# A change to a kernel

A Trainium2 kernel in raw Bass. Each change is traced through the code before it is run; then its result is given, and at the end why.

## The inputs

From the reference program:

~~~python
D_MODEL = 1024
BATCH = 1
SEQ = 256
DEPTH = 1
M_HEADS = 4
M_DQK = 128
M_DV = 128
M_CHUNK = 64
CONV_W = 4
F_HEADS = 8
F_DH = 64
Q_BLOCK = 128
N_EXPERTS = 32
TOP_K = 4
D_FF = D_MODEL
SWIGLU_ALPHA = 1.702
SWIGLU_LIMIT = 7.0
MOE_BLOCK = 256
DN_ALPHA = (2.0 * DEPTH) ** 0.25
DN_BETA = (8.0 * DEPTH) ** -0.25
LN_EPS = 1e-5
M_W = M_HEADS * M_DV
F_W = F_HEADS * F_DH
MQK_W = 2 * M_HEADS * M_DQK
MQK_OFF = 0
MV_OFF = MQK_OFF + MQK_W
MO_OFF = MV_OFF + M_W
MI_OFF = MO_OFF + M_W
MF_OFF = MI_OFF + M_HEADS
FQ_OFF = MF_OFF + M_HEADS
FK_OFF = FQ_OFF + F_W
FV_OFF = FK_OFF + F_W
FF_OFF = FV_OFF + F_W
GM_OFF = FF_OFF + F_HEADS
GF_OFF = GM_OFF + D_MODEL
IN_COLS = GF_OFF + D_MODEL
SPLIT_IDX = (MV_OFF, MO_OFF, MI_OFF, MF_OFF, FQ_OFF, FK_OFF, FV_OFF, FF_OFF, GM_OFF, GF_OFF)
kernel_name = "hybrid_mlstm_fox_moe_deepnorm"
_drawn_inputs = setup_inputs
def setup_inputs(seed: int = 0) -> dict:
    key = jax.random.key(seed)
    ks = jax.random.split(key, 20)
    L, D, E, F = DEPTH, D_MODEL, N_EXPERTS, D_FF
    def nrm(k, shape, scale):
        return jax.random.normal(k, shape, jnp.float32) * scale
    col_scale = np.ones((IN_COLS,), np.float32)
    col_scale[MV_OFF:MV_OFF + M_W] = DN_BETA
    col_scale[FV_OFF:FV_OFF + F_W] = DN_BETA
    b_off = np.zeros((IN_COLS,), np.float32)
    b_off[MF_OFF:MF_OFF + M_HEADS] = np.linspace(3.0, 6.0, M_HEADS)
    b_off[FF_OFF:FF_OFF + F_HEADS] = np.linspace(1.0, 5.0, F_HEADS)
    x = nrm(ks[0], (BATCH, SEQ, D), 1.0)
    w_in = nrm(ks[1], (L, D, IN_COLS), D ** -0.5) * jnp.asarray(col_scale)
    b_in = nrm(ks[2], (L, IN_COLS), 0.02) + jnp.asarray(b_off)
    m_conv_w = nrm(ks[3], (L, CONV_W, MQK_W), CONV_W ** -0.5)
    m_conv_b = nrm(ks[4], (L, MQK_W), 0.02)
    m_norm_g = 1.0 + nrm(ks[5], (L, M_W), 0.02)
    w_bm = nrm(ks[6], (L, M_W, D), DN_BETA * M_W ** -0.5)
    w_bf = nrm(ks[7], (L, F_W, D), DN_BETA * F_W ** -0.5)
    w_o = nrm(ks[8], (L, D, D), DN_BETA * D ** -0.5)
    ln1_g = 1.0 + nrm(ks[9], (L, D), 0.02)
    ln1_b = nrm(ks[10], (L, D), 0.02)
    w_router = nrm(ks[11], (L, D, E), D ** -0.5)
    b_router = nrm(ks[12], (L, E), 0.01)
    w_gu = nrm(ks[13], (L, E, D, 2 * F), DN_BETA * D ** -0.5)
    b_gu = nrm(ks[14], (L, E, 2 * F), 0.02)
    w_dn = nrm(ks[15], (L, E, F, D), DN_BETA * F ** -0.5)
    b_dn = nrm(ks[16], (L, E, D), 0.02)
    ln2_g = 1.0 + nrm(ks[17], (L, D), 0.02)
    ln2_b = nrm(ks[18], (L, D), 0.02)
    return {"x": x, "w_in": w_in, "b_in": b_in, "m_conv_w": m_conv_w, "m_conv_b": m_conv_b,
            "m_norm_g": m_norm_g, "w_bm": w_bm, "w_bf": w_bf, "w_o": w_o,
            "ln1_g": ln1_g, "ln1_b": ln1_b, "w_router": w_router, "b_router": b_router,
            "w_gu": w_gu, "b_gu": b_gu, "w_dn": w_dn, "b_dn": b_dn,
            "ln2_g": ln2_g, "ln2_b": ln2_b}
def setup_inputs(seed=0):
    import zlib
    import numpy as np
    out = dict(_drawn_inputs(seed))
    spreads = {}
    factors = {'m_conv_b': 8.0,
     'm_norm_g': 31.057,
     'b_router': 6.943,
     'b_gu': 8.0,
     'b_dn': 6.31,
     'ln2_g': 23.808,
     'ln2_b': 24.01,
     'w_bf': 3.361}
    for name, (base, spread) in spreads.items():
        noise = np.random.default_rng([zlib.crc32(name.encode()), seed]).standard_normal(out[name].shape)
        drawn = base * np.exp(spread * noise) if base else spread * noise
        out[name] = __import__('jax').numpy.asarray(drawn.astype(out[name].dtype))
    for name, factor in factors.items():
        out[name] = (out[name] * factor).astype(out[name].dtype)
    return out
~~~

## The kernel

This version passes the check below. Parts that the changes do not touch are left out, as marked.

~~~python
from contextlib import ExitStack
import concourse.bass as bass
# ... lines 3 to 8 stand in the diff
ACT = mybir.ActivationFunctionType
AX = mybir.AxisListType
P = 128
D = 1024
T = 256
TT = T // P
KC = D // P
M_HEADS, M_D = 4, 128
F_HEADS, F_D = 8, 64
# ... lines 18 to 27 left out
NEG = -1e30
# ... lines 29 to 42 stand in the diff
    ["N0", "V0"], ["B2", "V1"], ["N1", "V2"], ["B3", "V3"], ["N2"], ["N3"], [], [], [], [], [], [],
]
PARAM_ROWS = dict(mqk=0, mo=8, fq=12, fk=16, gm=20, gf=28, cw=36, cb=68, ng=76)
N_PARAM = 80
def build(nc, x, w_in, b_in, m_conv_w, m_conv_b, m_norm_g, w_bm, w_bf, w_o, ln1_g, ln1_b,
          w_router, b_router, w_gu, b_gu, w_dn, b_dn, ln2_g, ln2_b, out):
    with ExitStack() as ctx:
        def sb(name, shape, dt=F32):
            return ctx.enter_context(nc.sbuf_tensor(name, shape, dt))
# ... lines 52 to 68 stand in the diff
        maskT = sb("maskT", [P, P], BF16)
        maskS = sb("maskS", [P, P], BF16)
        identb = sb("identb", [P, P], BF16)
        ones_b = sb("ones_b", [P, P], BF16)
        below = sb("below", [P, P], BF16)
        upto3 = sb("upto3", [32, 3, 32], BF16)
        start64 = sb("start64", [32, 32], BF16)
# ... lines 76 to 88 stand in the diff
        fkz = fk_words.rearrange("p (b t) -> p b t", t=T)
        ln_g, ln_b = fk_words[:, 0:D], fk_words[:, D:2 * D]
        moe_at = at[0]
# ... lines 92 to 97 stand in the diff
        sel = take(F_HEADS * P).rearrange("p (h m) -> p h m", m=P)
# ... lines 99 to 109 stand in the diff
        param_raw = d_words[0:N_PARAM, 0:P]
        tmp_rows = d_words[0:64, 512:512 + 4 * T].rearrange("p (k t) -> p k t", t=T)
        hml_words = take(1024)
# ... lines 113 to 119 stand in the diff
        negmax = small[:, 0:32]
# ... lines 121 to 124 left out
        hrstd = small[:, 144:152]
# ... lines 126 to 129 left out
        colT = take(TT * 64).rearrange("p (a r) -> p a r", a=TT)
        em = take(8).rearrange("p (a h) -> p a h", a=TT)
        assert at[0] <= ARENA, at[0]
        at[0] = moe_at
# ... lines 134 to 143 left out
        at[0] = route_at
# ... lines 145 to 174 left out
        expert_row = sb("expert_row", [1, ITEMS], I32)
        items_end = sb("items_end", [1, E], I32)
        last_item = sb("last_item", [1, E], I32)
        x_in = sem("x_in"); wg_in = sem("wg_in"); par_in = sem("par_in"); gb_in = sem("gb_in")
# ... lines 179 to 196 stand in the diff
        hf_sb = sem("hf_sb"); dec_sb = sem("dec_sb"); ptm_sb = sem("ptm_sb"); num_sb = sem("num_sb")
        hvar = sem("hvar"); hstd = sem("hstd"); hn_sb = sem("hn_sb"); gates_sig = sem("gates_sig"); hm_sb = sem("hm_sb")
        y_sb = sem("y_sb"); var1 = sem("var1"); std1 = sem("std1"); h1_sb = sem("h1_sb")
        hT_v = sem("hT_v"); hT_a = sem("hT_a"); lgmax = sem("lgmax"); gexp_sb = sem("gexp_sb")
        mask_sb = sem("mask_sb"); nb_sb = sem("nb_sb"); gpg_sb = sem("gpg_sb"); gpgT_sb = sem("gpgT_sb"); own_sb = sem("own_sb")
        tables = sem("tables")
        v_chain = sem("v_chain"); a_chain = sem("a_chain")
        pick_sb = sem("pick_sb"); gated_sb = sem("gated_sb"); selb_sb = sem("selb_sb")
        glu_sb = sem("glu_sb"); sig_sb = sem("sig_sb"); act_sb = sem("act_sb"); moe_v = sem("moe_v")
        xg_sb = sem("xg_sb"); actT_sb = sem("actT_sb"); gatedT_sb = sem("gatedT_sb"); ydn_sb = sem("ydn_sb")
        var2 = sem("var2"); std2 = sem("std2"); fin_sb = sem("fin_sb")
        def chunks(w):
            return w.rearrange("(c p) n -> p c n", p=P)
        def rows(v):
            return v.rearrange("(r p) -> r p", p=P)
        win = w_in[0]
        bin_ = b_in[0]
        block = ctx.enter_context(nc.Block())
        @block.sync
# ... lines 216 to 221 stand in the diff
                sp.dma_start(gbias[dst:dst + n, :], bin_[src:src + n].rearrange("(p a) -> p a", a=1)).then_inc(gb_in, 16)
            for name, src in (("mqk", bin_[MQK:MQK + 1024]), ("mo", bin_[MO:MO + 512]), ("fq", bin_[FQ:FQ + 1024]),
                              ("gm", bin_[GM:GM + 2048]), ("cw", m_conv_w[0].rearrange("j n -> (j n)")),
                              ("cb", m_conv_b[0]), ("ng", m_norm_g[0])):
# ... lines 226 to 243 stand in the diff
            for tt in range(TT):
                sp.dma_start(vm[:, tt, :, 0:M_D], bin_[MV:MV + 512].rearrange("(a h d) -> a h d", a=1, h=M_HEADS)
# ... lines 246 to 265 stand in the diff
                        w_gu[0][bass.ds(e, 1), k * P:(k + 1) * P, :].rearrange("a p n -> p (a n)")
                    sp.dma_start(slot[k], src).then_inc(slot_in[k], 16)
                else:
                    f0 = (k - GU_SLOTS) * 2 * P
# ... lines 270 to 280 stand in the diff
                for k in range(RING):
                    sp.wait_ge(released, last * RING + (k + 1))
                    load_slot(k, e)
            sp.wait_ge(h1_sb, 2 * TT)
            sp.dma_start(ln_g, ln2_g[0:1, :].to_broadcast([P, D])).then_inc(ln2_in, 16)
            sp.dma_start(ln_b, ln2_b[0:1, :].to_broadcast([P, D])).then_inc(ln2_in, 16)
            for tt in range(TT):
                sp.wait_ge(fin_sb, tt + 1)
                sp.dma_start(out[0, tt * P:(tt + 1) * P, :], h[:, tt, :]).then_inc(out_done, 16)
# ... lines 290 to 293 left out
            def link(ins):
                count[0] += 1
                ins.then_inc(pool_chain, 1)
                pool.wait_ge(pool_chain, count[0])
# ... lines 298 to 353 left out
        def _(pe):
# ... lines 355 to 361 left out
            pe.wait_ge(consts, 1)
            pe.wait_ge(x_in, 16 * TT)
# ... lines 364 to 406 stand in the diff
                    pe.wait_ge(proj_sb, 12)
                    pe.wait_ge(rows_sb, 1)
                    pe.wait_ge(consts, 2)
                    pe.wait_ge(col_sb, 1)
# ... lines 411 to 453 left out
            def numerators(hd):
# ... lines 455 to 462 left out
                pe.matmul(o[:, T:T + M_D + 1], w[:, P:T], vm[:, 0, hd, :], start=True, stop=False)
                pe.matmul(o[:, T:T + M_D + 1], w[:, T:T + P], vm[:, 1, hd, :], start=False, stop=True).then_inc(N_ps, 1)
            kinds = {"S": scores, "T": turn, "V": values, "B": decay, "N": numerators}
# ... lines 466 to 504 stand in the diff
                for g in range(2):
# ... lines 506 to 609 left out
        def _(sc):
            count = [0]
            def link(ins):
# ... lines 613 to 631 stand in the diff
                if b >= 2:
# ... lines 633 to 643 stand in the diff
                sc.wait_ge(max_sb, u + 1)
                if u >= 2:
                    sc.wait_ge(T_ps, u - 1)
                for j in range(len(heads)):
                    last = sc.activation(pr[:, u % 2, j * n:(j + 1) * n], bank[2 + u % 2][:, j * n:(j + 1) * n], ACT.Exp,
                                         bias=negmax[:, 4 * u + j:4 * u + j + 1],
                                         accum_out=rsum[:, 4 * u + j:4 * u + j + 1])
                last.then_inc(exp_sb, 1)
            def decay_exp(hd):
                sc.wait_ge(B_ps, hd + 1)
                if hd >= 2:
                    sc.wait_ge(ptm_sb, hd - 1)
# ... lines 656 to 672 stand in the diff
            for tt in range(TT):
                sc.wait_ge(hT_ps, 2 * tt + 2)
                sc.copy(hT[:, 4:8, tt * P:(tt + 1) * P], bank[5 + 2 * tt][:, :].rearrange("p (c t) -> p c t", t=P)).then_inc(hT_a, 1)
            for tt in range(TT):
                sc.wait_ge(lgmax, tt + 1)
                sc.activation(gexp[:, tt, :], lg[:, tt, :], ACT.Exp, bias=ntop[:, tt:tt + 1]).then_inc(gexp_sb, 1)
# ... lines 679 to 684 left out
            with sc.Fori(0, n) as i:
# ... lines 686 to 690 left out
                sc.copy(gatedT, bank[1][:, 0:T].rearrange("p (a t) -> p a t", a=TT)).then_inc(gatedT_sb, 1)
                sc.wait_ge(released, i * RING + RING)
                sc.copy(ydn, bank[2][:, :]).then_inc(ydn_sb, 1)
            sc.wait_ge(var2, 1)
            sc.activation(lrstd, lrstd, ACT.Sqrt).then_inc(std2, 1)
        @block.vector
        def _(v):
            count = [0]
            def link(ins):
# ... lines 700 to 726 stand in the diff
                    v.wait_ge(qk_sb, b - 1)
                cw = PARAM_ROWS["cw"]
                u, o = upad[:, b % 2, :], cv[:, b % 2, :]
# ... lines 730 to 737 left out
            def silu(b):
                v.wait_ge(csig, b + 1)
                v.scalar_tensor_tensor(out=qk[:, b, :], in0=cv[:, b % 2, :], scalar=1.0 if b < 4 else M_D ** -0.5,
# ... lines 741 to 770 stand in the diff
                v.wait_ge(S_ps, u + 1)
                link(v.tensor_reduce(negmax[:, 4 * u:4 * u + k],
                                     bank[2 + u % 2][:, :].rearrange("p (k n) -> p k n", k=k), AX.X, ALU.max))
                v.tensor_scalar(negmax[:, 4 * u:4 * u + k], negmax[:, 4 * u:4 * u + k], -1.0, None, ALU.mult).then_inc(max_sb, 1)
# ... lines 775 to 818 left out
            dest = [mo[:, b, :] for b in range(4)] + [gm[:, b, :] for b in range(8)] + [gf[:, b, :] for b in range(8)]
            pcol = [8 + b for b in range(4)] + [20 + b for b in range(8)] + [28 + b for b in range(8)]
# ... lines 821 to 830 stand in the diff
                    link(v.reciprocal(hrstd, hrstd))
                    for tt in range(TT):
                        for hd in range(M_HEADS):
                            j = tt * M_HEADS + hd
# ... lines 835 to 853 stand in the diff
# ... lines 854 to 856 left out
            for tt in range(TT):
                for j in range(2):
                    v.wait_ge(mix_ps, 2 * tt + j + 1)
# ... lines 860 to 993 left out
~~~

## The check

Each version is built for the chip and then run in the instruction-level simulator with its race detector on. The run must end, and the outputs must be finite and agree with the reference within bounds. A version can fail by a data race, a semaphore race, a deadlock, NaN or inf, wrong values, a read of memory that it has not written, or a refusal by the build. The simulator fills memory that was never written with NaN and refuses most reads of bytes that still belong to an earlier tile.

## Change 1, to the kernel above

~~~diff
--- before.py
+++ after.py
@@ -3,6 +3,7 @@
 from concourse import mybir
 F32 = mybir.dt.float32
 BF16 = mybir.dt.bfloat16
+F32R = mybir.dt.float32r
 I32 = mybir.dt.int32
 U32 = mybir.dt.uint32
 ALU = mybir.AluOpType
@@ -29,14 +30,30 @@
 MQK, MV, MO, MI, MF, FQ, FK, FV, FF, GM, GF = 0, 1024, 1536, 2048, 2052, 2056, 2568, 3080, 3592, 3600, 4624
 GROUPS = [MQK, MQK + 512, MV, FQ, FK, FV, MO, GM, GM + 512, GF, GF + 512]
 TOKEN_MAJOR = {2, 5}
-REGION = [0, 1, 2, 3, 4, 5, 0, 1, 2, 3, 0, 4, 5, 1, 2]
 W_BM, W_BF, W_O0, W_O1 = 11, 12, 13, 14
+RAW_REGIONS = 3
 REGIONS = 6
 RWORDS = KC * 512
 ARENA = 21660
 SLOT_WORDS = 2 * D_FF
 RING = 2 * REGIONS
 GU_SLOTS = KC
+SPLITS = 4
+TAIL = ["Y0", "Y1", "Y2", "O0", "Y3", "O1", "Y4", "O2", "Y5", "O3", "Y6", "Y7", "O4", "O5", "O6", "O7"]
+TAIL_AT = 4 * len(GROUPS)
+N_SPLIT = TAIL_AT + len(TAIL)
+BLOCK_UNIT, BLOCK_BANK = [], []
+for _g in range(len(GROUPS)):
+    if _g in TOKEN_MAJOR:
+        BLOCK_UNIT += [4 * _g + 3] * TT
+        BLOCK_BANK += [6, 7]
+    else:
+        BLOCK_UNIT += [4 * _g + q for q in range(4)]
+        BLOCK_BANK += [0, 1, 0, 1]
+def tail_unit(name):
+    return TAIL_AT + TAIL.index(name)
+def last_unit(n):
+    return 4 * n + 3 if n < 11 else tail_unit({W_BM: "Y7", W_BF: "Y7", W_O0: "O3", W_O1: "O7"}[n])
 UNITS = [(1, [2 * u, 2 * u + 1]) for u in range(4)] + [(0, [0, 1, 2, 3]), (0, [4, 5, 6, 7])]
 STEPS = [
     ["S0"], ["S1"], ["T0", "S2"], ["T1", "S3"], ["T2", "S4"], ["T3", "S5"], ["T4", "B0"], ["T5", "B1"],
@@ -52,17 +69,45 @@
         def sem(name):
             return ctx.enter_context(nc.semaphore(name))
         bank = [ctx.enter_context(nc.psum_tensor(f"bank{b}", [P, 512], F32)) for b in range(8)]
+        with ExitStack() as early:
+            early.enter_context(nc.sbuf_tensor("below_split", [P, RAW_REGIONS * RWORDS], F32))
+            split = early.enter_context(nc.sbuf_tensor("split", [P, (REGIONS - RAW_REGIONS) * RWORDS], F32R))
+            heads_split = early.enter_context(nc.sbuf_tensor("heads_split", [P, 5120], F32R))
         ring = sb("ring", [P, REGIONS * RWORDS])
+        arena = sb("arena", [P, ARENA])
+        at = [0]
+        def parts(words, n, t):
+            w = n * t
+            return [words[:, k * w:(k + 1) * w].rearrange("p (b t) -> p b t", t=t) for k in range(2)]
+        x_hi, x_lo = parts(split[:, 0:2 * KC * T], KC, T)
+        y_hi, y_lo = x_hi, x_lo
+        w_split = [split[:, 2 * KC * T + 2 * KC * P * k:2 * KC * T + 2 * KC * P * (k + 1)] for k in range(SPLITS)]
+        hm_hi, hm_lo = parts(heads_split[:, 0:2048], 4, T)
+        hf_hi, hf_lo = parts(heads_split[:, 3072:5120], 4, T)
         def region(n):
-            r = REGION[n]
-            return ring[:, r * RWORDS:(r + 1) * RWORDS]
-        wblk = [region(n).rearrange("p (c n) -> p c n", n=512) for n in range(11)]
-        wbm_sb = region(W_BM).rearrange("p (c n) -> p c n", n=D)
-        wbf_sb = region(W_BF).rearrange("p (c n) -> p c n", n=D)
-        wo_sb = [region(n).rearrange("p (c n) -> p c n", n=512) for n in (W_O0, W_O1)]
+            at_ = (n % RAW_REGIONS) * RWORDS
+            return ring[:, at_:at_ + RWORDS]
+        def raw_pieces(k):
+            if k < TAIL_AT:
+                g, q = k // 4, k % 4
+                w = region(g).rearrange("p (c n) -> p c n", n=512)
+                return g, [w[:, 2 * q:2 * q + 2, :] if g in TOKEN_MAJOR else w[:, :, q * P:(q + 1) * P]]
+            kind, f = TAIL[k - TAIL_AT][0], int(TAIL[k - TAIL_AT][1])
+            if kind == "Y":
+                return W_BF, [region(n).rearrange("p (c n) -> p c n", n=D)[:, :, f * P:(f + 1) * P] for n in (W_BM, W_BF)]
+            n = W_O0 + f // 4
+            return n, [region(n).rearrange("p (c n) -> p c n", n=D)[:, f % 4, :]]
+        def split_pieces(k, part):
+            w = w_split[k % SPLITS][:, part * KC * P:(part + 1) * KC * P]
+            if k < TAIL_AT and k // 4 in TOKEN_MAJOR:
+                return [w.rearrange("p (c n) -> p c n", n=512)]
+            if k < TAIL_AT:
+                return [w.rearrange("p (c n) -> p c n", n=P)]
+            if TAIL[k - TAIL_AT][0] == "Y":
+                return [w[:, b * 512:(b + 1) * 512].rearrange("p (c n) -> p c n", n=P) for b in range(2)]
+            return [w]
         slot = [ring[:, k * SLOT_WORDS:(k + 1) * SLOT_WORDS] for k in range(RING)]
         h = sb("h", [P, TT, D])
-        hT = sb("hT", [P, KC, T])
         bias3 = sb("bias3", [96, 3 * D], BF16)
         ident = sb("ident", [P, P])
         aident = sb("aident", [P, P])
@@ -76,13 +121,10 @@
         param = sb("param", [P, N_PARAM])
         gbias = sb("gbias", [P, 1])
         wr = sb("wr", [P, KC, E])
-        arena = sb("arena", [P, ARENA])
-        at = [0]
         def take(words):
             at[0] += words
             return arena[:, at[0] - words:at[0]]
         qk = take(2048).rearrange("p (b t) -> p b t", t=T)
-        hmT = qk[:, 0:4, :]
         fqT = take(1024).rearrange("p (b t) -> p b t", t=T)
         hfT = fqT
         fk_words = take(2048)
@@ -92,6 +134,8 @@
         gm = take(2048).rearrange("p (b t) -> p b t", t=T)
         gf = take(2048).rearrange("p (b t) -> p b t", t=T)
         mo = take(1024).rearrange("p (b t) -> p b t", t=T)
+        hmT = mo
+        hT = gf
         moe_end, route_at = at[0], at[0]
         vm = take(TT * M_HEADS * (M_D + 1)).rearrange("p (a h d) -> p a h d", a=TT, h=M_HEADS)
         fv = take(TT * 512).rearrange("p (a n) -> p a n", a=TT)
@@ -99,11 +143,11 @@
         route_end = at[0]
         pt_words = take(6 * 512)
         PT = pt_words.rearrange("p (u n) -> p u n", n=512)
-        yT = pt_words[:, 0:2048].rearrange("p (b t) -> p b t", t=T)
         bias_raw = pt_words[0:96, :]
         p_words = take(1024)
         pr = p_words.rearrange("p (b n) -> p b n", n=512)
         wg = p_words[:, 0:KC * 96].rearrange("p (c n) -> p c n", n=96)
+        ones256 = p_words[0:64, KC * 96:KC * 96 + T]
         d_words = take(4 * 384)
         dec = d_words[:, 0:768].rearrange("p (b n) -> p b n", n=384)
         ptm = d_words[:, 768:1536].rearrange("p (b n) -> p b n", n=384)
@@ -113,7 +157,6 @@
         hml = hml_words.rearrange("p (a h d) -> p a h d", a=TT, h=M_HEADS)
         cv = hml_words[:, 0:512].rearrange("p (b t) -> p b t", t=T)
         sg_c = hml_words[:, 512:1024].rearrange("p (b t) -> p b t", t=T)
-        ones256 = sg_c[0:64, 0, :]
         rowpack, rowM, rowF = take(T), take(T), take(T)
         upad = take(2 * (T + 4)).rearrange("p (b t) -> p b t", b=2)
         small = take(256)
@@ -179,18 +222,20 @@
         bias_in = sem("bias_in"); vb_in = sem("vb_in"); wr_in = sem("wr_in"); br_in = sem("br_in")
         ln1_in = sem("ln1_in"); ln2_in = sem("ln2_in")
         blk_in = [sem(f"blk_in{n}") for n in range(15)]
+        hi_sb = sem("hi_sb"); lo_sb = sem("lo_sb"); unit_used = sem("unit_used")
         slot_in = [sem(f"slot_in{k}") for k in range(RING)]
         out_done = sem("out_done")
         consts = sem("consts"); pool_chain = sem("pool_chain"); wg_zero = sem("wg_zero")
         bias3_done = sem("bias3_done"); iotas = sem("iotas")
         xT_ps = sem("xT_ps"); par_ps = sem("par_ps"); gate_ps = sem("gate_ps"); col_ps = sem("col_ps")
-        proj_ps = sem("proj_ps"); S_ps = sem("S_ps"); T_ps = sem("T_ps"); V_ps = sem("V_ps")
-        B_ps = sem("B_ps"); N_ps = sem("N_ps"); hm_ps = sem("hm_ps"); y_ps = sem("y_ps"); mix_ps = sem("mix_ps")
+        S_ps = sem("S_ps"); T_ps = sem("T_ps"); V_ps = sem("V_ps")
+        B_ps = sem("B_ps"); N_ps = sem("N_ps"); hm_ps = sem("hm_ps"); mix_ps = sem("mix_ps")
         hT_ps = sem("hT_ps"); lg_ps = sem("lg_ps"); cnt_ps = sem("cnt_ps"); end_ps = sem("end_ps")
         gpgT_ps = sem("gpgT_ps"); item_ps = sem("item_ps")
         released = sem("released")
         scat_ps = sem("scat_ps"); xg_ps = sem("xg_ps"); tr_ps = sem("tr_ps"); dn_ps = sem("dn_ps")
-        xT_v = sem("xT_v"); xT_a = sem("xT_a"); par_sb = sem("par_sb"); u_sb = sem("u_sb"); qk_sb = sem("qk_sb")
+        x_hi_sb = sem("x_hi_sb"); x_lo_sb = sem("x_lo_sb"); xT_a = sem("xT_a"); hf_hi_sb = sem("hf_hi_sb")
+        hf_lo_sb = sem("hf_lo_sb"); hm_hi_sb = sem("hm_hi_sb"); hm_lo_sb = sem("hm_lo_sb"); par_sb = sem("par_sb"); u_sb = sem("u_sb"); qk_sb = sem("qk_sb")
         proj_sb = sem("proj_sb"); logexp = sem("logexp"); z_sb = sem("z_sb"); rows_sb = sem("rows_sb")
         col_sb = sem("col_sb"); em_sb = sem("em_sb"); conv_sb = sem("conv_sb"); csig = sem("csig")
         max_sb = sem("max_sb"); exp_sb = sem("exp_sb"); prob_sb = sem("prob_sb"); PT_sb = sem("PT_sb")
@@ -216,6 +261,14 @@
         def _(sp):
             for tt in range(TT):
                 sp.dma_start(h[:, tt, :], x[0, tt * P:(tt + 1) * P, :]).then_inc(x_in, 16)
+            def load_block(n):
+                if n < 11:
+                    sp.dma_start(region(n).rearrange("p (c n) -> p c n", n=512),
+                                 chunks(win[:, GROUPS[n]:GROUPS[n] + 512])).then_inc(blk_in[n], 16)
+                else:
+                    src = {W_BM: w_bm[0], W_BF: w_bf[0], W_O0: w_o[0][0:512, :], W_O1: w_o[0][512:D, :]}[n]
+                    sp.dma_start(region(n).rearrange("p (c n) -> p c n", n=D), chunks(src)).then_inc(blk_in[n], 16)
+            load_block(0)
             sp.wait_ge(wg_zero, 1)
             for dst, src, n in ((0, MF, 4), (32, FF, 8), (64, MI, 4)):
                 sp.dma_start(wg[:, :, dst:dst + n], chunks(win[:, src:src + n])).then_inc(wg_in, 16)
@@ -226,18 +279,8 @@
                 r = PARAM_ROWS[name]
                 src = rows(src)
                 sp.dma_start(param_raw[r:r + src.shape[0], :], src).then_inc(par_in, 16)
-            def load_block(n):
-                if n < 11:
-                    sp.dma_start(wblk[n], chunks(win[:, GROUPS[n]:GROUPS[n] + 512])).then_inc(blk_in[n], 16)
-                elif n == W_BM:
-                    sp.dma_start(wbm_sb, chunks(w_bm[0])).then_inc(blk_in[n], 16)
-                elif n == W_BF:
-                    sp.dma_start(wbf_sb, chunks(w_bf[0])).then_inc(blk_in[n], 16)
-                else:
-                    j = n - W_O0
-                    sp.dma_start(wo_sb[j], chunks(w_o[0][:, j * 512:(j + 1) * 512])).then_inc(blk_in[n], 16)
-            for n in range(2):
-                load_block(n)
+            load_block(1)
+            load_block(2)
             for g in range(3):
                 sp.dma_start(bias_raw[32 * g:32 * g + 32, 0:2 * D], b_gu[0]).then_inc(bias_in, 16)
                 sp.dma_start(bias_raw[32 * g:32 * g + 32, 2 * D:3 * D], b_dn[0]).then_inc(bias_in, 16)
@@ -246,20 +289,16 @@
                              .to_broadcast([P, M_HEADS, M_D])).then_inc(vb_in, 16)
                 sp.dma_start(fv[:, tt, :], bin_[FV:FV + 512].rearrange("(a n) -> a n", a=1)
                              .to_broadcast([P, 512])).then_inc(vb_in, 16)
-            for n in range(2, 6):
+            sp.dma_start(wr[:, :, :], chunks(w_router[0])).then_inc(wr_in, 16)
+            def load_when_split(n):
+                sp.wait_ge(lo_sb, last_unit(n - RAW_REGIONS) + 1)
                 load_block(n)
-            sp.dma_start(wr[:, :, :], chunks(w_router[0])).then_inc(wr_in, 16)
-            done_after = {0: 4, 1: 8, 2: 10, 3: 14, 4: 18, 5: 20, 6: 24, 7: 28, 8: 32, 9: 36, 10: 40}
-            for n in (6, 7, 8, 9, W_BM, W_BF, 10, W_O0, W_O1):
-                before = max(m for m in range(n) if REGION[m] == REGION[n])
-                sp.wait_ge(proj_ps, done_after[before])
-                load_block(n)
-            sp.wait_ge(S_ps, len(UNITS))
-            sp.dma_start(ln_g, ln1_g[0:1, :].to_broadcast([P, D])).then_inc(ln1_in, 16)
-            sp.dma_start(ln_b, ln1_b[0:1, :].to_broadcast([P, D])).then_inc(ln1_in, 16)
+            for n in range(3, W_O1):
+                load_when_split(n)
             sp.wait_ge(N_ps, M_HEADS)
             sp.wait_ge(V_ps, 4)
             sp.dma_start(br, b_router[0:1, :].to_broadcast([P, E])).then_inc(br_in, 16)
+            load_when_split(W_O1)
             def load_slot(k, e):
                 if k < GU_SLOTS:
                     src = w_gu[0, e, k * P:(k + 1) * P, :] if isinstance(e, int) else \
@@ -270,11 +309,19 @@
                     src = chunks(w_dn[0, e, f0:f0 + 2 * P, :]) if isinstance(e, int) else \
                         w_dn[0][bass.ds(e, 1), f0:f0 + 2 * P, :].rearrange("a (c p) n -> p (a c) n", p=P)
                     sp.dma_start(slot[k].rearrange("p (c n) -> p c n", n=D), src).then_inc(slot_in[k], 16)
-            for slots, signal, value in (((6, 7), proj_ps, 36), ((0, 1), proj_ps, 40), ((8, 9, 10, 11), y_ps, KC),
-                                         ((2, 3, 4, 5), mix_ps, 4)):
-                sp.wait_ge(signal, value)
-                for k in slots:
+            for n in (W_BF, W_O0):
+                sp.wait_ge(lo_sb, last_unit(n) + 1)
+                for k in range(2 * (n % RAW_REGIONS), 2 * (n % RAW_REGIONS) + 2):
                     load_slot(k, 0)
+            sp.wait_ge(unit_used, tail_unit("Y7") + 1)
+            sp.dma_start(ln_g, ln1_g[0:1, :].to_broadcast([P, D])).then_inc(ln1_in, 16)
+            sp.dma_start(ln_b, ln1_b[0:1, :].to_broadcast([P, D])).then_inc(ln1_in, 16)
+            sp.wait_ge(lo_sb, N_SPLIT)
+            for k in (4, 5):
+                load_slot(k, 0)
+            sp.wait_ge(mix_ps, 2 * TT)
+            for k in range(2 * RAW_REGIONS, RING):
+                load_slot(k, 0)
             sp.wait_ge(tables, 1)
             with sp.Fori(1, E) as e:
                 last = sp.value_load(last_item[0:1, bass.ds(e - 1, 1)], min_val=0, max_val=MAX_ITEMS - 1)
@@ -364,43 +411,52 @@
             transposes(h, [4, 5, 6, 7], xT_ps)
             pe.wait_ge(par_in, 16 * 7)
             pe.transpose(bank[3][:, 0:N_PARAM], param_raw, ident[0:N_PARAM, 0:N_PARAM]).then_inc(par_ps, 1)
+            def product(out, stationary, moving, start, stop):
+                (s_hi, s_lo), (m_hi, m_lo) = stationary, moving
+                pe.matmul(out, s_hi, m_hi, start=start, stop=False)
+                pe.matmul(out, s_hi, m_lo, start=False, stop=False)
+                return pe.matmul(out, s_lo, m_hi, start=False, stop=stop)
+            state = {"unit": 0}
+            def project(g, q):
+                k = state["unit"]
+                state["unit"] += 1
+                pe.wait_ge(lo_sb, k + 1)
+                w = [split_pieces(k, part)[0] for part in range(2)]
+                if g in TOKEN_MAJOR:
+                    if q == 0 and g > min(TOKEN_MAJOR):
+                        pe.wait_ge(proj_sb, 2)
+                    for tt in range(TT):
+                        for c in range(2):
+                            f = 2 * q + c
+                            last = product(bank[6 + tt][:, :], [x[:, f, tt * P:(tt + 1) * P] for x in (x_hi, x_lo)],
+                                           [p[:, c, :] for p in w], f == 0, f == KC - 1)
+                else:
+                    n = BLOCK_UNIT.index(k)
+                    before = [m for m in range(n) if BLOCK_BANK[m] == BLOCK_BANK[n]]
+                    if before and before[-1] < 8:
+                        pe.wait_ge(u_sb, before[-1] + 1)
+                    elif before:
+                        pe.wait_ge(proj_sb, before[-1] - 7)
+                    for c in range(KC):
+                        last = product(bank[BLOCK_BANK[n]][:, 0:T], [p[:, c, :] for p in w],
+                                       (x_hi[:, c, :], x_lo[:, c, :]), c == 0, c == KC - 1)
+                last.then_inc(unit_used, 1)
+            pe.wait_ge(x_lo_sb, 4)
+            project(0, 0)
+            project(0, 1)
             pe.wait_ge(wg_in, 48)
-            pe.wait_ge(xT_v, 2)
-            pe.wait_ge(xT_a, 2)
+            pe.wait_ge(xT_a, 4)
             for c in range(KC):
                 last = pe.matmul(bank[2][0:96, 0:T], wg[:, c, :], hT[:, c, :], start=(c == 0), stop=(c == KC - 1))
             last.then_inc(gate_ps, 1)
-            state = {"block": 0}
-            def free_bank(n):
-                m = n - 2
-                if 0 <= m < 8:
-                    pe.wait_ge(u_sb, m + 1)
-                elif m >= 8:
-                    pe.wait_ge(proj_sb, m - 7)
-            def project(g, b):
-                n = state["block"]
-                if b == 0:
-                    pe.wait_ge(blk_in[g], 16)
-                free_bank(n)
-                for c in range(KC):
-                    if g in TOKEN_MAJOR:
-                        last = pe.matmul(bank[n % 2][:, :], hT[:, c, b * P:(b + 1) * P], wblk[g][:, c, :],
-                                         start=(c == 0), stop=(c == KC - 1))
-                    else:
-                        last = pe.matmul(bank[n % 2][:, 0:T], wblk[g][:, c, b * P:(b + 1) * P], hT[:, c, :],
-                                         start=(c == 0), stop=(c == KC - 1))
-                last.then_inc(proj_ps, 1)
-                state["block"] += 1
-            for b in range(4):
-                project(0, b)
-            pe.wait_ge(rows_sb, 1)
-            pe.wait_ge(par_sb, 1)
-            for tt in range(TT):
-                last = pe.transpose(bank[3][:, tt * P:(tt + 1) * P], rowpack[:, tt * P:(tt + 1) * P], ident[:, :])
-            last.then_inc(col_ps, 1)
-            for g in range(1, 6):
-                for b in range(2 if g in TOKEN_MAJOR else 4):
-                    project(g, b)
+            for k in range(2, 24):
+                project(k // 4, k % 4)
+                if k == 8:
+                    pe.wait_ge(rows_sb, 1)
+                    pe.wait_ge(par_sb, 1)
+                    for tt in range(TT):
+                        last = pe.transpose(bank[3][:, tt * P:(tt + 1) * P], rowpack[:, tt * P:(tt + 1) * P], ident[:, :])
+                    last.then_inc(col_ps, 1)
             def scores(u):
                 tt, heads = UNITS[u]
                 if u == 0:
@@ -466,39 +522,53 @@
             for k, steps in enumerate(STEPS):
                 for s in steps:
                     kinds[s[0]](int(s[1]))
+                if k == 18:
+                    pe.wait_ge(hn_sb, 1)
+                    for b in range(2):
+                        for j in range(2):
+                            for tt in range(TT):
+                                last = pe.transpose(bank[2 + b][:, (j * TT + tt) * P:(j * TT + tt + 1) * P],
+                                                    hml[:, tt, 2 * b + j, :], ident[:, :])
+                        last.then_inc(hm_ps, 1)
                 project(6 + k // 4, k % 4)
-            pe.wait_ge(hn_sb, 1)
-            for b in range(2):
-                for j in range(2):
-                    for tt in range(TT):
-                        last = pe.transpose(bank[2 + b][:, (j * TT + tt) * P:(j * TT + tt + 1) * P],
-                                            hml[:, tt, 2 * b + j, :], ident[:, :])
-                last.then_inc(hm_ps, 1)
-            for f in range(KC):
+            def branches(f):
+                k = tail_unit(f"Y{f}")
                 if f == 0:
-                    pe.wait_ge(hm_sb, 4)
-                    pe.wait_ge(hf_sb, 4)
+                    pe.wait_ge(hm_lo_sb, 2)
+                    pe.wait_ge(hf_lo_sb, 1)
                     pe.wait_ge(num_sb, 4)
-                    pe.wait_ge(blk_in[W_BM], 16)
-                    pe.wait_ge(blk_in[W_BF], 16)
                 if f >= 2:
                     pe.wait_ge(y_sb, f - 1)
-                for c in range(4):
-                    pe.matmul(bank[4 + f % 2][:, 0:T], wbm_sb[:, c, f * P:(f + 1) * P], hmT[:, c, :],
-                              start=(c == 0), stop=(c == 3))
-                for c in range(4):
-                    last = pe.matmul(bank[6 + f % 2][:, 0:T], wbf_sb[:, c, f * P:(f + 1) * P], hfT[:, c, :],
-                                     start=(c == 0), stop=(c == 3))
-                last.then_inc(y_ps, 1)
+                pe.wait_ge(lo_sb, k + 1)
+                for b, (hi, lo) in enumerate(((hm_hi, hm_lo), (hf_hi, hf_lo))):
+                    w = [split_pieces(k, part)[b] for part in range(2)]
+                    for c in range(4):
+                        last = product(bank[4 + 2 * b + f % 2][:, 0:T], [p[:, c, :] for p in w], (hi[:, c, :], lo[:, c, :]),
+                                       c == 0, c == 3)
+                last.then_inc(unit_used, 1)
+            def mix(c, tt, j):
+                w = [split_pieces(tail_unit(f"O{c}"), part)[0][:, j * 512:(j + 1) * 512] for part in range(2)]
+                return product(bank[2 * tt + j][:, :], [y[:, c, tt * P:(tt + 1) * P] for y in (y_hi, y_lo)], w,
+                               c == 0, c == KC - 1)
+            def mix_both(c):
+                if c == 0:
+                    pe.wait_ge(proj_sb, 32)
+                    pe.wait_ge(hm_sb, 2)
+                pe.wait_ge(lo_sb, tail_unit(f"O{c}") + 1)
+                pe.wait_ge(y_sb, c + 1)
+                for tt in range(TT):
+                    for j in range(2):
+                        last = mix(c, tt, j)
+                last.then_inc(unit_used, 1)
+            for name in TAIL[:-SPLITS]:
+                (branches if name[0] == "Y" else mix_both)(int(name[1]))
             for tt in range(TT):
                 for j in range(2):
-                    if tt == 0:
-                        pe.wait_ge(blk_in[W_O0 + j], 16)
-                    for c in range(KC):
+                    for c in range(KC - SPLITS, KC):
                         if tt == 0 and j == 0:
+                            pe.wait_ge(lo_sb, tail_unit(f"O{c}") + 1)
                             pe.wait_ge(y_sb, c + 1)
-                        last = pe.matmul(bank[2 * tt + j][:, :], yT[:, c, tt * P:(tt + 1) * P], wo_sb[j][:, c, :],
-                                         start=(c == 0), stop=(c == KC - 1))
+                        last = mix(c, tt, j)
                     last.then_inc(mix_ps, 1)
             pe.wait_ge(wr_in, 16)
             for tt in range(TT):
@@ -613,19 +683,34 @@
                 count[0] += 1
                 ins.then_inc(a_chain, 1)
                 sc.wait_ge(a_chain, count[0])
-            for g in (2, 3):
+            def split_high(k):
+                n, pieces = raw_pieces(k)
+                if k in (0, TAIL_AT) or raw_pieces(k - 1)[0] != n:
+                    sc.wait_ge(blk_in[n], 16)
+                    if n == W_BF:
+                        sc.wait_ge(blk_in[W_BM], 16)
+                if k >= SPLITS:
+                    sc.wait_ge(unit_used, k - SPLITS + 1)
+                for src, dst in zip(pieces, split_pieces(k, 0)):
+                    last = sc.copy(dst, src)
+                last.then_inc(hi_sb, 1)
+            for g in range(4):
                 sc.wait_ge(xT_ps, g + 1)
+                sc.copy(x_hi[:, 2 * g:2 * g + 2, :], bank[4 + g][:, :].rearrange("p (c t) -> p c t", t=T)).then_inc(x_hi_sb, 1)
+            for k in range(2):
+                split_high(k)
+            for g in range(4):
+                sc.wait_ge(x_lo_sb, g + 1)
                 sc.copy(hT[:, 2 * g:2 * g + 2, :], bank[4 + g][:, :].rearrange("p (c t) -> p c t", t=T)).then_inc(xT_a, 1)
-            sc.wait_ge(z_sb, 1)
-            link(sc.activation(tmp_rows[:, 2, :], tmp_rows[:, 1, :], ACT.Exp))
-            sc.activation(tmp_rows[:, 1, :], tmp_rows[:, 2, :], ACT.Ln, bias=1.0).then_inc(logexp, 1)
+            for k in range(2, SPLITS):
+                split_high(k)
             def conv_sigmoid(b):
                 sc.wait_ge(conv_sb, b + 1)
                 if b >= 2:
                     sc.wait_ge(qk_sb, b - 1)
                 sc.activation(sg_c[:, b % 2, :], cv[:, b % 2, :], ACT.Sigmoid).then_inc(csig, 1)
             for b in range(8):
-                sc.wait_ge(proj_ps, b + 1)
+                sc.wait_ge(unit_used, b + 1)
                 if b == 0:
                     sc.wait_ge(par_sb, 1)
                     sc.wait_ge(consts, 2)
@@ -633,11 +718,19 @@
                     sc.wait_ge(conv_sb, b - 1)
                 sc.activation(upad[:, b % 2, 3:3 + T], bank[b % 2][:, 0:T], ACT.Identity,
                               bias=param[:, b:b + 1]).then_inc(u_sb, 1)
+                split_high(b + SPLITS)
                 if b >= 1:
                     conv_sigmoid(b - 1)
+                if b == 2:
+                    sc.wait_ge(z_sb, 1)
+                    link(sc.activation(tmp_rows[:, 2, :], tmp_rows[:, 1, :], ACT.Exp))
+                    sc.activation(tmp_rows[:, 1, :], tmp_rows[:, 2, :], ACT.Ln, bias=1.0).then_inc(logexp, 1)
             conv_sigmoid(7)
-            sc.wait_ge(col_sb, 1)
-            sc.activation(em, colT[:, :, 32:36], ACT.Exp).then_inc(em_sb, 1)
+            for k in range(8, 24):
+                split_high(k + SPLITS)
+                if k == 12:
+                    sc.wait_ge(col_sb, 1)
+                    sc.activation(em, colT[:, :, 32:36], ACT.Exp).then_inc(em_sb, 1)
             def softmax_exp(u):
                 tt, heads = UNITS[u]
                 n = (tt + 1) * P
@@ -656,17 +749,36 @@
                 for s, (o, n) in enumerate(((0, T), (T, P))):
                     sc.activation(dec[:, hd % 2, o:o + n], bank[2][:, o:o + n], ACT.Exp,
                                   bias=colT[:, s, hd:hd + 1]).then_inc(dec_sb, 1)
-            for steps in STEPS:
+            def open_gate(g, blocks):
+                sc.wait_ge(proj_sb, blocks)
+                sc.activation(g, g, ACT.Sigmoid).then_inc(gates_sig, 1)
+            for k, steps in enumerate(STEPS):
                 for s in steps:
                     if s[0] == "S":
                         softmax_exp(int(s[1]))
                     if s[0] == "B":
                         decay_exp(int(s[1]))
-            sc.wait_ge(hvar, 1)
-            sc.activation(hrstd, hrstd, ACT.Sqrt).then_inc(hstd, 1)
-            for g, blocks in ((mo, 16), (gm, 24), (gf[:, 0:4, :], 28), (gf[:, 4:8, :], 32)):
-                sc.wait_ge(proj_sb, blocks)
-                sc.activation(g, g, ACT.Sigmoid).then_inc(gates_sig, 1)
+                split_high(24 + k + SPLITS)
+                if k == 12:
+                    open_gate(mo, 16)
+                if k == 13:
+                    open_gate(gm[:, 0:4, :], 24)
+                if k == 14:
+                    sc.wait_ge(hf_sb, 4)
+                    sc.copy(hf_hi, hfT).then_inc(hf_hi_sb, 1)
+                if k == 15:
+                    sc.wait_ge(hvar, 1)
+                    sc.activation(hrstd, hrstd, ACT.Sqrt).then_inc(hstd, 1)
+                if k == 16:
+                    open_gate(gm[:, 4:8, :], 24)
+                if k == 17:
+                    open_gate(gf[:, 0:4, :], 28)
+            for b in range(2):
+                sc.wait_ge(hm_sb, b + 1)
+                sc.copy(hm_hi[:, 2 * b:2 * b + 2, :], hmT[:, 2 * b:2 * b + 2, :]).then_inc(hm_hi_sb, 1)
+            open_gate(gf[:, 4:8, :], 32)
+            for k in range(TAIL_AT + SPLITS, N_SPLIT):
+                split_high(k)
             for tt in range(TT):
                 sc.wait_ge(var1, tt + 1)
                 sc.activation(lrstd[:, tt:tt + 1], lrstd[:, tt:tt + 1], ACT.Sqrt).then_inc(std1, 1)
@@ -700,27 +812,37 @@
                 count[0] += 1
                 ins.then_inc(v_chain, 1)
                 v.wait_ge(v_chain, count[0])
-            for g in (0, 1):
-                v.wait_ge(xT_ps, g + 1)
-                v.tensor_copy(hT[:, 2 * g:2 * g + 2, :], bank[4 + g][:, :].rearrange("p (c t) -> p c t", t=T)).then_inc(xT_v, 1)
+            def split_low(k):
+                v.wait_ge(hi_sb, k + 1)
+                for src, hi, lo in zip(raw_pieces(k)[1], split_pieces(k, 0), split_pieces(k, 1)):
+                    last = v.tensor_tensor(lo, src, hi.bitcast(F32), ALU.subtract)
+                last.then_inc(lo_sb, 1)
+            for g in range(4):
+                v.wait_ge(x_hi_sb, g + 1)
+                v.tensor_tensor(x_lo[:, 2 * g:2 * g + 2, :], bank[4 + g][:, :].rearrange("p (c t) -> p c t", t=T),
+                                x_hi[:, 2 * g:2 * g + 2, :].bitcast(F32), ALU.subtract).then_inc(x_lo_sb, 1)
             v.wait_ge(par_ps, 1)
             v.tensor_copy(param[:, :], bank[3][:, 0:N_PARAM]).then_inc(par_sb, 1)
-            v.wait_ge(gate_ps, 1)
-            v.wait_ge(gb_in, 48)
+            for k in range(SPLITS):
+                split_low(k)
             z, ln1p, logf, gate_in = (tmp_rows[:, k, :] for k in range(4))
-            link(v.tensor_scalar(z, bank[2][0:64, 0:T], gbias[0:64, :], None, ALU.add))
-            v.scalar_tensor_tensor(out=ln1p, in0=z, scalar=-1.0, in1=z, op0=ALU.mult, op1=ALU.min).then_inc(z_sb, 1)
-            v.tensor_scalar(gate_in[0:4, :], bank[2][64:68, 0:T], gbias[64:68, :], None, ALU.add)
-            v.wait_ge(logexp, 1)
-            link(v.scalar_tensor_tensor(out=logf, in0=z, scalar=0.0, in1=ln1p, op0=ALU.min, op1=ALU.subtract))
-            v.wait_ge(consts, 2)
-            link(v.tensor_tensor_scan(z, ones256, logf, 0.0, ALU.mult, ALU.add))
-            link(v.tensor_tensor(rowpack[0:4, :], gate_in[0:4, :], z[0:4, :], ALU.subtract))
-            link(v.tensor_tensor_scan(ln1p[0:4, :], rowpack[0:4, :], rowpack[0:4, :], 0.0, ALU.max, ALU.max))
-            v.tensor_scalar(rowM[0:4, :], ln1p[0:4, :], -1.0, None, ALU.mult)
-            v.scalar_tensor_tensor(out=rowpack[32:36, :], in0=z[0:4, :], scalar=-1.0, in1=ln1p[0:4, :],
-                                   op0=ALU.mult, op1=ALU.subtract)
-            v.tensor_scalar(rowF[0:8, :], z[32:40, :], -1.0, None, ALU.mult).then_inc(rows_sb, 1)
+            def gate_inputs():
+                v.wait_ge(gate_ps, 1)
+                v.wait_ge(gb_in, 48)
+                link(v.tensor_scalar(z, bank[2][0:64, 0:T], gbias[0:64, :], None, ALU.add))
+                v.scalar_tensor_tensor(out=ln1p, in0=z, scalar=-1.0, in1=z, op0=ALU.mult, op1=ALU.min).then_inc(z_sb, 1)
+                v.tensor_scalar(gate_in[0:4, :], bank[2][64:68, 0:T], gbias[64:68, :], None, ALU.add)
+            def gate_rows():
+                v.wait_ge(logexp, 1)
+                link(v.scalar_tensor_tensor(out=logf, in0=z, scalar=0.0, in1=ln1p, op0=ALU.min, op1=ALU.subtract))
+                v.wait_ge(consts, 2)
+                link(v.tensor_tensor_scan(z, ones256, logf, 0.0, ALU.mult, ALU.add))
+                link(v.tensor_tensor(rowpack[0:4, :], gate_in[0:4, :], z[0:4, :], ALU.subtract))
+                link(v.tensor_tensor_scan(ln1p[0:4, :], rowpack[0:4, :], rowpack[0:4, :], 0.0, ALU.max, ALU.max))
+                v.tensor_scalar(rowM[0:4, :], ln1p[0:4, :], -1.0, None, ALU.mult)
+                v.scalar_tensor_tensor(out=rowpack[32:36, :], in0=z[0:4, :], scalar=-1.0, in1=ln1p[0:4, :],
+                                       op0=ALU.mult, op1=ALU.subtract)
+                v.tensor_scalar(rowF[0:8, :], z[32:40, :], -1.0, None, ALU.mult).then_inc(rows_sb, 1)
             def conv(b):
                 v.wait_ge(u_sb, b + 1)
                 if b >= 2:
@@ -741,30 +863,37 @@
                                        in1=sg_c[:, b % 2, :], op0=ALU.mult, op1=ALU.mult).then_inc(qk_sb, 1)
             for b in range(8):
                 conv(b)
-                if b == 4:
-                    v.wait_ge(col_ps, 1)
-                    v.tensor_copy(colT, bank[3][:, 0:TT * P].rearrange("p (a r) -> p a r", a=TT)[:, :, 0:64]).then_inc(col_sb, 1)
+                split_low(b + SPLITS)
+                if b == 1:
+                    gate_inputs()
+                if b == 3:
+                    gate_rows()
                 if b >= 1:
                     silu(b - 1)
             silu(7)
-            v.wait_ge(vb_in, 64)
-            for tt in range(TT):
-                v.wait_ge(proj_ps, 9 + tt)
-                v.tensor_tensor(vm[:, tt, :, 0:M_D], bank[tt % 2][:, :].rearrange("p (h d) -> p h d", h=M_HEADS),
-                                vm[:, tt, :, 0:M_D], ALU.add).then_inc(proj_sb, 1)
-            for b in range(4):
-                v.wait_ge(proj_ps, 11 + b)
-                v.tensor_scalar(fqT[:, b, :], bank[b % 2][:, 0:T], param[:, 12 + b:13 + b], F_D ** -0.5,
-                                ALU.add, ALU.mult).then_inc(proj_sb, 1)
-            for b in range(4):
-                v.wait_ge(proj_ps, 15 + b)
-                for j in range(2):
-                    r = slice(64 * j, 64 * j + 64)
-                    last = v.tensor_scalar(fkz[r, 2 * b + j, :], bank[b % 2][r, 0:T], param[r, 16 + b:17 + b], None, ALU.add)
-                last.then_inc(proj_sb, 1)
-            for tt in range(TT):
-                v.wait_ge(proj_ps, 19 + tt)
-                v.tensor_tensor(fv[:, tt, :], bank[tt % 2][:, :], fv[:, tt, :], ALU.add).then_inc(proj_sb, 1)
+            for k in range(8, 24):
+                v.wait_ge(unit_used, k + 1)
+                split_low(k + SPLITS)
+                if k == 9:
+                    v.wait_ge(col_ps, 1)
+                    v.tensor_copy(colT, bank[3][:, 0:TT * P].rearrange("p (a r) -> p a r", a=TT)[:, :, 0:64]).then_inc(col_sb, 1)
+                b = k % 4
+                if k == 11:
+                    v.wait_ge(vb_in, 64)
+                    for tt in range(TT):
+                        v.tensor_tensor(vm[:, tt, :, 0:M_D], bank[6 + tt][:, :].rearrange("p (h d) -> p h d", h=M_HEADS),
+                                        vm[:, tt, :, 0:M_D], ALU.add).then_inc(proj_sb, 1)
+                elif 12 <= k < 16:
+                    v.tensor_scalar(fqT[:, b, :], bank[b % 2][:, 0:T], param[:, 12 + b:13 + b], F_D ** -0.5,
+                                    ALU.add, ALU.mult).then_inc(proj_sb, 1)
+                elif 16 <= k < 20:
+                    for j in range(2):
+                        r = slice(64 * j, 64 * j + 64)
+                        last = v.tensor_scalar(fkz[r, 2 * b + j, :], bank[b % 2][r, 0:T], param[r, 16 + b:17 + b], None, ALU.add)
+                    last.then_inc(proj_sb, 1)
+                elif k == 23:
+                    for tt in range(TT):
+                        v.tensor_tensor(fv[:, tt, :], bank[6 + tt][:, :], fv[:, tt, :], ALU.add).then_inc(proj_sb, 1)
             def row_max(u):
                 tt, heads = UNITS[u]
                 k = len(heads)
@@ -821,10 +950,10 @@
             for k, steps in enumerate(STEPS):
                 for s in after.get(k, []) + [s for s in steps if s[0] != "B"]:
                     kinds[s[0]](int(s[1]))
-                v.wait_ge(proj_ps, 21 + k)
+                v.wait_ge(unit_used, 24 + k + 1)
                 v.tensor_scalar(dest[k], bank[k % 2][:, 0:T], param[:, pcol[k]:pcol[k] + 1], None, ALU.add).then_inc(proj_sb, 1)
+                split_low(24 + k + SPLITS)
                 if k == 13:
-                    v.wait_ge(proj_sb, 26)
                     v.tensor_scalar(hrstd, hstat.rearrange("p (k s) -> p k s", s=2)[:, :, 1], LN_EPS, None, ALU.add).then_inc(hvar, 1)
                 if k == 15:
                     v.wait_ge(hstd, 1)
@@ -835,19 +964,36 @@
                             last = v.tensor_scalar(hml[:, tt, hd, :], hml[:, tt, hd, :], hstat[:, 2 * j:2 * j + 1],
                                                    hrstd[:, j:j + 1], ALU.subtract, ALU.mult)
                     last.then_inc(hn_sb, 1)
-            v.wait_ge(gates_sig, 1)
-            for hd in range(M_HEADS):
-                v.wait_ge(hm_ps, hd // 2 + 1)
-                ng = PARAM_ROWS["ng"] + hd
-                v.scalar_tensor_tensor(out=hmT[:, hd, :], in0=bank[2 + hd // 2][:, (hd % 2) * T:(hd % 2 + 1) * T],
-                                       scalar=param[:, ng:ng + 1], in1=mo[:, hd, :], op0=ALU.mult, op1=ALU.mult).then_inc(hm_sb, 1)
-            yt = upad.rearrange("p b t -> p (b t)")[:, 0:2 * T].rearrange("p (b t) -> p b t", t=T)
-            for f in range(KC):
-                v.wait_ge(y_ps, f + 1)
-                v.wait_ge(gates_sig, 3 + f // 4)
-                v.tensor_tensor(yT[:, f, :], bank[4 + f % 2][:, 0:T], gm[:, f, :], ALU.mult)
-                link(v.tensor_tensor(yt[:, f % 2, :], bank[6 + f % 2][:, 0:T], gf[:, f, :], ALU.mult))
-                v.tensor_tensor(yT[:, f, :], yT[:, f, :], yt[:, f % 2, :], ALU.add).then_inc(y_sb, 1)
+                if k == 16:
+                    v.wait_ge(hf_hi_sb, 1)
+                    v.tensor_tensor(hf_lo, hfT, hf_hi.bitcast(F32), ALU.subtract).then_inc(hf_lo_sb, 1)
+                if k == 18:
+                    v.wait_ge(gates_sig, 1)
+                    for b in range(2):
+                        v.wait_ge(hm_ps, b + 1)
+                        for hd in (2 * b, 2 * b + 1):
+                            ng = PARAM_ROWS["ng"] + hd
+                            last = v.scalar_tensor_tensor(out=hmT[:, hd, :], in0=bank[2 + b][:, (hd % 2) * T:(hd % 2 + 1) * T],
+                                                          scalar=param[:, ng:ng + 1], in1=mo[:, hd, :],
+                                                          op0=ALU.mult, op1=ALU.mult)
+                        last.then_inc(hm_sb, 1)
+            def merge(f):
+                v.wait_ge(unit_used, tail_unit(f"Y{f}") + 1)
+                v.wait_ge(gates_sig, 5 if f >= 4 else 4)
+                v.tensor_tensor(gm[:, f, :], bank[4 + f % 2][:, 0:T], gm[:, f, :], ALU.mult)
+                link(v.tensor_tensor(gf[:, f, :], bank[6 + f % 2][:, 0:T], gf[:, f, :], ALU.mult))
+                link(v.tensor_tensor(gm[:, f, :], gm[:, f, :], gf[:, f, :], ALU.add))
+                link(v.tensor_copy(y_hi[:, f, :], gm[:, f, :]))
+                v.tensor_tensor(y_lo[:, f, :], gm[:, f, :], y_hi[:, f, :].bitcast(F32), ALU.subtract).then_inc(y_sb, 1)
+            for b in range(2):
+                v.wait_ge(hm_hi_sb, b + 1)
+                v.tensor_tensor(hm_lo[:, 2 * b:2 * b + 2, :], hmT[:, 2 * b:2 * b + 2, :],
+                                hm_hi[:, 2 * b:2 * b + 2, :].bitcast(F32), ALU.subtract).then_inc(hm_lo_sb, 1)
+            for t, name in enumerate(TAIL):
+                if name[0] == "Y":
+                    merge(int(name[1]))
+                if t + SPLITS < len(TAIL):
+                    split_low(TAIL_AT + t + SPLITS)
             def statistics(src, tt):
                 for j in range(2):
                     last = v.bn_stats(bn6[:, 12 * tt + 6 * j:12 * tt + 6 * j + 6], src(j))
~~~

### Trace

1. Hunks, in order.
 - Constants: `REGION` goes. `RAW_REGIONS = 3`, `SPLITS = 4`, `TAIL`, `BLOCK_UNIT` and `BLOCK_BANK` arrive.
 - Allocation: `below_split`, `split` and `heads_split` are allocated and released, then `ring` and `arena` take the same addresses. `x_hi/x_lo`, `w_split`, `hm_hi/lo` and `hf_hi/lo` are F32R views.
 - Aliases: `hmT = mo`, `hT = gf`, `ones256` moves to `p_words`, `yT` goes.
 - Semaphores: `proj_ps`, `y_ps` and `xT_v` go. `hi_sb`, `lo_sb`, `unit_used` and others arrive.
 - Sync: block loads from block 3 on follow `lo_sb`, and slot and ln1 loads follow `lo_sb`, `unit_used` or `mix_ps`.
 - PE: three-product matmuls, 44 projection units and a 16-unit tail. Token-major groups use banks 6 and 7.
 - ScalarE: `split_high`, and gates opened inside the steps.
 - VectorE: `split_low`, gate work moved into the conv loop, `merge`. `v.wait_ge(proj_sb, 26)` is removed at k == 13.

2. Addresses. `below_split` is 3*4096 = 12288 words and `split` another 12288, together `ring`'s 24576. `heads_split` then covers arena words 0..5119. `split` holds 2*8*256 = 4096 words of x plus 4*2048 of weights, exactly 12288. `hm_*` lies on `qk` (0..2047) and `hf_*` on `fk_words` (3072..5119). The persistent total shrinks by the old `hT`. This reading assumes released space is handed out again from the same base, as the layout intends.

3. Does a split slot get overwritten early? `split_high(k)` waits `unit_used >= k-3`. k=4 waits 1 (unit 0 done), k=28 waits 25, k=59 waits 56. PE increments 44 times, plus 12 for `TAIL[:-SPLITS]`, making 56. The low half follows `hi_sb`, and PE follows `lo_sb`. Slots are safe and the last count is reachable.

4. Raw regions. Block 3 waits `lo_sb` 4. W_BM (11) waits group 8's last unit 35, so 36. W_BF waits 40, W_O0 waits 44. W_O1 (14) waits `last_unit(11)` = tail Y7 = 55, so 56. `split_low(55)` comes at t=7 and needs `unit_used` 52 (O2), which needs no W_O1 data. Vector then stalls at t=8 for `hi_sb` 57, but `merge(5)` precedes that, so Y6 and Y7 find `y_sb` 5 and 6. No cycle arises.

5. Head of the kernel. ScalarE copies `x_hi` and Vector subtracts into `x_lo`; ScalarE reads the same bank again only after `x_lo_sb`, so the two readers never share a bank. PE starts unit 0 after `x_lo_sb` 4 and the gate matmul after `xT_a` 4. At b=2 ScalarE waits `z_sb`, which Vector gives at b=1 after `gate_ps`, which PE gives after unit 1. `gate_rows` at b=3 needs `logexp` from ScalarE's b=2. PE waits `rows_sb` only after unit 8. All of this advances.

6. Banks. Unit 2 waits `u_sb` 1. Unit 12 is block 10 and follows block 6, hence `u_sb` 7. Unit 14 is block 12 and waits `proj_sb` 3, the third increment. Unit 24 is block 20 after block 16, `proj_sb` 9. Group 5 waits `proj_sb` 2 before reusing banks 6 and 7. Each accumulation has one start and its bank to itself.

7. Steps. PE at step k needs `lo_sb` 25+k, made by Vector at step k-4. ScalarE at step k waits `unit_used` 25+k only after its own S or B work. At k=15, `split_high(43)` precedes `hstd`, and Vector's `split_low(43)` precedes its wait for `hstd`; both are fed by unit 39. At k=18 PE waits `hn_sb` from k=15. This closes too.

8. Are `hT = gf` and `hmT = mo` safe? The gate matmul reads `hT` before `gate_ps`, and Vector writes `gf` only from k=12. `hmT` is multiplied in place on identical slices after `gates_sig` 1. `hm_hi` overwrites `qk` after `hm_sb`, past the numerators. `hf_hi` overwrites `fkz` after `hf_sb` 4. ln1 overwrites `hf_*` after Y7's matmuls. `y_hi` overwrites `x_hi` after unit 44, behind every projection. MoE uses of that arena stretch are partly unprinted.

9. `ones256` sits at words 768..1023 of `p_words`, beside `wg`'s 768. `pr` overwrites it only after `max_sb`, which Vector signals after the scan. The gate counts are 4 for f<4 and 5 after, matching the five `open_gate` calls.

10. F32R operands: both sides of every product are F32R, written by converting copies or subtractions; 512 columns fill one bank. The shapes (`[P,2,512]`, `[P,8,128]`, two `[P,4,128]`, `[P,1024]`) agree with the raw pieces.

11. The removed wait. Before the change, step 13 issued `v.tensor_scalar(dest[k], ...).then_inc(proj_sb, 1)`, bringing `proj_sb` to 13+13 = 26, and then waited for 26 before `v.tensor_scalar(hrstd, hstat..., LN_EPS, ...)`. Vector was waiting on its own completion, which covered the `hstat` writes that its head statistics (N3 at step 13) had just issued. Does another wait now stand there?

12. Candidates. `v.wait_ge(unit_used, 38)`: PE's unit 37 needs `lo_sb` 38 (Vector step 9) and `proj_sb` 24 (block 31, step 11), neither later than N3's Vector work. `split_low(41)` waits `hi_sb` 42: ScalarE's `split_high(41)` needs `unit_used` 38 and earlier blocks only. Nothing on that path follows Vector's step-13 statistics. `split_low` increments `lo_sb`, but Vector never waits on it.

13. Does program order suffice? The Trainium skill says the pipeline drain does not make a same-engine read-after-write safe and asks for a semaphore. It also measured that one intervening Vector op removes the stale read on silicon, so values may well be right. The kernel, however, guards its dependent Vector pairs with `link`, as its race check seems to demand, and the old line already had an op between yet waited. The statistics lines are left out; if their last write is itself linked, the removal is harmless, though the old self-wait would then have had no purpose.

14. Other same-engine pairs. `merge` links gf, the sum and `y_hi`. `hf_lo` and `hm_lo` read Vector's own results through ScalarE's `hf_hi_sb`/`hm_hi_sb`. The k=15 reads of `hstat` are covered through `hvar` and `hstd`.

15. Weighing: the semaphore graph advances, the banks are separated and the aliases are ordered. The one guard removed without a replacement is the self-wait in front of the `hstat` read at k == 13. The forecast is a data race on `hstat`, with doubt because the writing lines are not printed.

Verdict before the run: it fails with a data race (chance of passing: 42 in 100).

### Result

The version failed with a data race.

~~~text
RaceCondition: Single-core race (core 0)
READ(arena) without proper synchronization with prior op WRITE(arena) which is DVE instruction #200, but this READ is only synchronized with DVE instructions through #199.
Prior Instruction I-2855 : DVE BNStatsAggregate wait:S[v_chain]>=61 out=[dt.float32@arena_set+21406:[[21660, 128], [1, 2]]] in=[dt.float32@arena_set+21430:[[21660, 128], [1, 6]]] 
Current Instruction I-2860 : DVE TensorScalarPtr out=[dt.float32@arena_set+21408:[[21660, 128], [1, 8]]] in=[dt.float32@arena_set+21393:[[21660, 128], [2, 8]], 0.00001] op0=AluOpType.add reverse0=False op1=AluOpType.bypass reverse1=False apply_transpose=False is_tensor_scalar_addr=False is_scalar_tensor_tensor=False is_tensor_tensor_scan=False negate_second_output=False  update:S[hvar]++1
~~~

## Trying a fix

Step 11 found it. Prior I-2855, DVE #200, writes words 21406 and 21407; current I-2860 reads `hstat` from 21393 in steps of 2, ending at 21407, while synchronized only through #199. The removed `v.wait_ge(proj_sb, 26)` must return there: 12 + 14 increments.

~~~diff
--- before.py
+++ after.py
@@ -955,4 +955,5 @@
                 split_low(24 + k + SPLITS)
                 if k == 13:
+                    v.wait_ge(proj_sb, 26)
                     v.tensor_scalar(hrstd, hstat.rearrange("p (k s) -> p k s", s=2)[:, :, 1], LN_EPS, None, ALU.add).then_inc(hvar, 1)
                 if k == 15:
~~~

The 26th `proj_sb` increment comes from the Vector projection op of step 13, issued after the last statistics write and before the wait, so it covers #200 and cannot deadlock. No space or count changes. The printed merge, `hf_lo` and `hm_lo` chains look ordered. The remaining risk is a later fault that this one hid, mainly in the unprinted MoE code that shares the arena with `hT = gf`. Chance of passing: 80 in 100.

The patched version passed the check.

The pass confirms that the restored wait closes the reported race and that no other fault stops this check; the patched version was not run on a chip. It cures the fault and takes back only the removal of this wait; Vector waits for its own step-13 `dest[k]` write again. That this write follows the last statistics write rested on left-out lines. A wait for `lo_sb` 42 after `split_low(41)` would likely serve too.

## Why change 1 failed

The deciding rule is the check's own: a Vector read needs a wait or an explicit drain that covers the earlier Vector write of those bytes, even though both are on the same engine. Before the change, the self-wait on the step's own `proj_sb` increment protected the `hstat` read. The Trainium skill measured on trn2 that one intervening Vector op removes such a stale read. Here the `dest[k]` write and `split_low(41)` intervene, so a chip would likely read correctly; this was not run.

The trace in hindsight. Steps 11 to 13 decided it: the removed self-wait was found, and the surviving waits, `unit_used` 38 and `hi_sb` 42, were shown not to cover the statistics. Step 11's total of 26 is right, but its sum of 13+13 is false: the projections before the steps give 12 increments (2 + 4 + 4 + 2), and steps 0 to 13 give 14. Steps 12 and 13 hold. Steps 13 and 15 left a doubt over the left-out lines that write `hstat`; the message settles it, since the last aggregate is printed without a semaphore update. The patched version keeps everything else of the change, so the semaphore graph, aliases and F32R operands of steps 2 to 10 passed the simulator's check too.

To carry over. When a change removes a Vector wait on the engine's own increment, look for another wait that covers every earlier Vector write of the bytes that a later Vector instruction reads; intervening instructions did not satisfy this race check.
